# A change to a kernel

A Trainium2 kernel in Tile. Each change is traced through the code before it is run; then its result is given, and at the end why.

## The inputs

From the reference program:

~~~python
D_MODEL = 1024
BATCH = 1
SEQ = 256
DEPTH = 1
POOL_WINDOWS = (2, 4, 8, 16)
POOL_GROUPS = len(POOL_WINDOWS)
POOL_WIDTH = D_MODEL // 2
POOL_GROUP_DIM = POOL_WIDTH // POOL_GROUPS
ATTN_HEADS = 8
HEAD_DIM = 64
ATTN_WIDTH = ATTN_HEADS * HEAD_DIM
MOBA_BLOCK = 256
MOBA_TOPK = 3
MOBA_Q_CHUNK = 64
ROPE_THETA = 500000.0
ROT_DIM = HEAD_DIM // 4
N_BRANCHES = 2
IN_PROJ_WIDTH = POOL_WIDTH + 3 * ATTN_WIDTH + N_BRANCHES * D_MODEL
PEER_HEADS = 8
PEER_NKEYS = 128
PEER_EXPERTS = PEER_NKEYS * PEER_NKEYS
PEER_QDIM = 256
PEER_HALF = PEER_QDIM // 2
PEER_TOPK = 16
PEER_TOKEN_CHUNK = 128
EPS = 1e-6
NEG = -1e30
CHUNK = 64
N_HEADS_A = 8
N_HEADS_B = 8
D_A = N_HEADS_A * HEAD_DIM
D_B = N_HEADS_B * HEAD_DIM
D_MIX = D_A + D_B
N_LEFT_CHUNKS = 8
BAND_CHUNKS = N_LEFT_CHUNKS + 1
REL_CLIP = 128
Q_BLOCK = 128
D_FF = 2816
CONV_WIDTH = 3
LN_EPS = 1e-5
DEEPNORM_ALPHA = (2.0 * DEPTH) ** 0.25
DEEPNORM_BETA = (8.0 * DEPTH) ** -0.25
PROJ_COLS = 3 * D_A + N_HEADS_A + 3 * D_B
def setup_inputs(seed=0):
    out = dict(first_inputs(seed))
    for name, value in second_inputs(seed + 1).items():
        if name != "x":
            out[name + "_2"] = value
    return out
def setup_inputs(seed=0):
    import zlib
    import numpy as np
    out = dict(_drawn_inputs(seed))
    spreads = {}
    factors = {'b_ada': 4.549,
     'norm_mix_g': 8.0,
     'pool_scale': 3.049,
     'norm_ffn_g': 18.483,
     'norm_final_g': 2.731,
     'b_forget_2': 37.784,
     'rel_bias_2': 3.541,
     'ln1_b_2': 2.828,
     'conv_b_2': 6.493,
     'ln2_b_2': 2.839}
    for name, (base, spread) in spreads.items():
        noise = np.random.default_rng([zlib.crc32(name.encode()), seed]).standard_normal(out[name].shape)
        drawn = base * np.exp(spread * noise) if base else spread * noise
        out[name] = __import__('jax').numpy.asarray(drawn.astype(out[name].dtype))
    for name, factor in factors.items():
        out[name] = (out[name] * factor).astype(out[name].dtype)
    return out
~~~

## The kernel

This version passes the check below. Parts that the changes do not touch are left out, as marked.

~~~python
from contextlib import ExitStack
import concourse.bass as bass
import concourse.tile as tile
from concourse import mybir
from concourse._compat import with_exitstack
F32 = mybir.dt.float32
F32R = mybir.dt.float32r
I32 = mybir.dt.int32
U32 = mybir.dt.uint32
AF = mybir.ActivationFunctionType
OP = mybir.AluOpType
AX = mybir.AxisListType
T, D = 256, 1024
KC = D // 128
NKEY = 128
NH, K = 8, 16
BIG = 1e30
EPS = 1e-6
LN_EPS = 1e-5
ALPHA = 2.0 ** 0.25
D_FF = 2816
FC = D_FF // 128
class Weights:
    def __init__(self, nc, pool, blocks, raw_ahead, split_ahead):
        self.nc, self.pool, self.blocks = nc, pool, blocks
        self.raw_ahead, self.split_ahead = raw_ahead, split_ahead
        self.raw, self.parts, self.ring, self.n_raw, self.n_split = {}, {}, set(), 0, 0
        self.elsewhere = set()
        self.limit, self.queue = len(blocks), nc.sync
    def _tile(self, i, tag, dt, bufs):
        a, b = self.blocks[i][1]
        t = self.pool.tile([128, 1056], dt, tag=tag, name=tag, bufs=bufs)
        return t[:, :a * b].rearrange("p (a b) -> p a b", a=a)
    def _split(self, i):
        raw = self.raw[i]
        if not self.blocks[i][2]:
            self.parts[i] = raw
            return
        hi = self._tile(i, "hi", F32R, self.split_ahead)
        lo = self._tile(i, "lo", F32R, self.split_ahead)
        self.nc.scalar.copy(hi, raw)
        self.nc.vector.tensor_tensor(lo, raw, hi.bitcast(F32), op=OP.subtract)
        self.parts[i] = (hi, lo)
        self.ring.discard(i)
    def place(self, i, t):
        a, b = self.blocks[i][1]
        self.raw[i] = t[:, :a * b].rearrange("p (a b) -> p a b", a=a)
        self.queue.dma_start(self.raw[i], self.blocks[i][0])
    def prefetch(self, upto=None):
        upto = min(len(self.blocks) if upto is None else upto, self.limit)
        while self.n_raw < upto and (self.n_raw in self.elsewhere or len(self.ring) < self.raw_ahead):
            i = self.n_raw
            if i not in self.elsewhere:
                self.raw[i] = self._tile(i, "raw", F32, self.raw_ahead)
                self.queue.dma_start(self.raw[i], self.blocks[i][0])
                self.ring.add(i)
            self.n_raw += 1
    def ensure(self, first, upto):
        self.ring = {i for i in self.ring if i >= first}
        self.prefetch()
        while self.n_split < min(upto, self.n_raw):
            self._split(self.n_split)
            self.n_split += 1
            self.prefetch()
    def get(self, i, ahead=None):
        self.ensure(i, i + (ahead or self.split_ahead))
        return self.parts.pop(i)
class Steps:
    def __init__(self, *gens):
        self.gens = list(gens)
    def run(self, n=1):
        for _ in range(n):
            while self.gens:
                try:
                    next(self.gens[0])
                    break
                except StopIteration:
                    self.gens.pop(0)
    def drain(self):
        while self.gens:
            self.run()
@with_exitstack
def fused_blocks_kernel(ctx: ExitStack, tc: tile.TileContext, a, out: bass.AP):
    nc = tc.nc
    ctx.enter_context(tc.manual_schedule())
    const = ctx.enter_context(tc.tile_pool(name="const", bufs=1))
    big = ctx.enter_context(tc.tile_pool(name="big", bufs=1))
    wpool = ctx.enter_context(tc.tile_pool(name="wpool", bufs=1))
    ps = ctx.enter_context(tc.tile_pool(name="ps", bufs=1, space=bass.MemoryType.PSUM))
    def slot(tag, name, dt=F32):
        return big.tile([128, 2064 if tag in "CD" else 2048], dt, tag=tag, name=name)[:, 0:2048]
    def slot3(tag, name, a_, dt=F32):
        return slot(tag, name, dt).rearrange("p (a b) -> p a b", a=a_)
    mm_pool = []
    def open_mm():
        mm_es = ExitStack()
        mm_pool[:] = [mm_es, mm_es.enter_context(tc.tile_pool(name="mm", bufs=2, space=bass.MemoryType.PSUM))]
    def close_mm():
        mm_pool[0].close()
    def mm_tile():
        return mm_pool[1].tile([128, 512], F32, tag="mm", name="mm")
    def aux_tile(name="aux"):
        return ps.tile([128, 512], F32, tag="aux", name=name, bufs=2)
    def mm3(o, lh, ll, rh, rl, first, last):
        nc.tensor.matmul(o, lh, rh, start=first, stop=False)
        nc.tensor.matmul(o, lh, rl, start=False, stop=False)
        nc.tensor.matmul(o, ll, rh, start=False, stop=last)
    def keep_clock(o, x, n):
        for _ in range(n):
            nc.tensor.matmul(o, x[:, 0, 0:128], x[:, 0:2, :], start=True, stop=True)
    def split(hi, lo, src):
        nc.scalar.copy(hi, src)
        nc.vector.tensor_tensor(lo, src, hi.bitcast(F32), op=OP.subtract)
    blocks, W = [], {}
    def block(src, shape, do_split=True):
        blocks.append((src, shape, do_split))
        return len(blocks) - 1
    def cols(key, w, c0, n):
        src = w[:, c0:c0 + n].rearrange("(k p) f -> p k f", p=128)
        W[key] = [block(src[:, k:k + 4], (4, n)) for k in range(0, w.shape[0] // 128, 4)]
    def add_dot(n):
        W["dot", n] = block(a["w_ada_t"][n * 128:(n + 1) * 128].rearrange("p (o f) -> p o f", o=1), (1, 1024), False)
    def add_ada(g, kc, half):
        c0 = g * 2048 + half * 1024
        W["ada", g, kc, half] = block(a["w_ada"][0][kc * 128:(kc + 1) * 128, c0:c0 + 1024]
                                      .rearrange("p (o f) -> p o f", o=2), (2, 512), False)
    def in_block(j, g):
        src = a["w_in"][0][g * 512:(g + 1) * 512, j * 256:(j + 1) * 256].rearrange("(k p) f -> p k f", p=128)
        W.setdefault(("in", j), []).append(block(src, (4, 256)))
    FIRST, ADA_STEPS = (2, 3, 4, 5, 6, 7), (2, 2)
# ... lines 131 to 162 left out
            for kc in (2 * j - 2, 2 * j - 1):
                W["down", kc] = block(w_down[kc * 128:(kc + 1) * 128].rearrange("p (o f) -> p o f", o=1), (1, 1024))
    ws = Weights(nc, wpool, blocks, 7, 6)
    wq_blocks = [i for j in range(8) for i in W["wq", j]]
    WQ_SLOTS = {"G": 4, "K": 14, "J": 6, "I": 2}
    IN_SLOTS = {'A': [(0, 0), (0, 1)]}
    ws.elsewhere = {wq_blocks[first + n] for first in WQ_SLOTS.values() for n in range(2)}
    ws.elsewhere |= {W["in", j][g] for slot_blocks in IN_SLOTS.values() for j, g in slot_blocks}
    def place(tag):
        first = WQ_SLOTS[tag]
        t = slot3(tag, "wq" + tag, 2)
        for n in range(2):
            ws.place(wq_blocks[first + n], t[:, n])
    side, ada_side = [Steps()], [Steps()]
    def ends(outs, i, kc, n):
        return kc == 0 and i == 0, kc == n - 1 and i == len(outs) - 1
    def token_major(key, acts, outs, steps=(1, 1), shared=True, evac=None):
        n = len(W[key]) * 4
        for g, i in enumerate(W[key]):
            w = ws.get(i)
            for t, o in enumerate(outs):
                ts = slice(t * 128, (t + 1) * 128)
                for k in range(4):
                    kc = 4 * g + k
                    h, l = acts(kc)
                    mm3(o, h[:, ts], l[:, ts], w[0][:, k, :], w[1][:, k, :], *(ends(outs, t, kc, n) if shared else (kc == 0, kc == n - 1)))
            if evac and i == W[key][-1]:
                evac()
            ada_side[0].run(ADA_STEPS[g])
            side[0].run(steps[g])
    def feature_major(key, acts, outs, steps=(1, 1), evac=None):
        n = len(W[key]) * 4
        for g, i in enumerate(W[key]):
            w = ws.get(i)
            for f, o in enumerate(outs):
                fs = slice(f * 128, (f + 1) * 128)
                for k in range(4):
                    kc = 4 * g + k
                    h, l = acts(kc)
                    mm3(o, w[0][:, k, fs], w[1][:, k, fs], h, l, *ends(outs, f, kc, n))
            if evac and i == W[key][-1]:
                evac()
            ada_side[0].run(ADA_STEPS[g])
            side[0].run(steps[g])
    def parts(hi, lo):
        return lambda kc: (hi[:, kc, :], lo[:, kc, :])
    def halves(o):
        return [o[:, 0:256], o[:, 256:512]]
    def pair3(o):
        return o.rearrange("p (c t) -> p c t", c=2)
    c_col = const.tile([128, 2, KC], F32, name="c_col")
    nc.sync.dma_start(c_col[:, 0], a["c_t"])
    ada_buf = slot3("A", "ada_buf", 2)
    c_all, ada_out = ada_buf[:, 0], ada_buf[:, 1]
    nc.sync.dma_start(c_all, a["c"].to_broadcast([128, D]))
    xT = slot3("B", "xT", KC)
    nc.sync.dma_start(xT, a["x_t"])
    vcol = const.tile([128, 76], F32, name="vcol")
    nc.sync.dma_start(vcol, a["cols1"])
    ws.prefetch(6)
    ident = const.tile([128, 128], F32, name="ident")
    nc.scalar.dma_start(ident, a["ident"])
    es = ExitStack()
    tmp = es.enter_context(tc.tile_pool(name="tmp1", bufs=2))
    pp = es.enter_context(tc.tile_pool(name="pp1", bufs=1, space=bass.MemoryType.PSUM))
    open_mm()
    ones = const.tile([128, 128], F32, name="ones")
    nc.vector.memset(ones, 1.0)
    eps_t = const.tile([128, 2], F32, name="eps_t")
    nc.vector.memset(eps_t[:, 0:1], EPS)
    nc.vector.memset(eps_t[:, 1:2], LN_EPS)
    nc.scalar.activation(ada_out, c_all, AF.Sigmoid)
    nc.vector.tensor_tensor(c_all, c_all, ada_out, op=OP.mult)
    nc.scalar.activation(c_col[:, 1], c_col[:, 0], AF.Sigmoid)
    G_MIX, P_SCALE, G_FFN, G_FIN = 48, 56, 60, 68
    modc = const.tile([128, 48], F32, name="modc")
    def square_sums(o, sq, dcs):
        for dc in dcs:
            for t in range(2):
                nc.tensor.matmul(o[:, t:t + 1], sq[:, dc, t * 128:(t + 1) * 128], ones[:, 0:1],
                                 start=dc == 0 and t == 0, stop=dc == KC - 1 and t == 1)
    def rstd_rows(o, rstd):
        nc.scalar.activation(rstd, o[:, 0:2], AF.Sqrt, bias=eps_t[:, 0:1], scale=1.0 / D)
        nc.vector.reciprocal(rstd, rstd)
        rows = o[:, 128:384]
        for t in range(2):
            nc.tensor.matmul(rows[:, t * 128:(t + 1) * 128], rstd[:, t:t + 1].to_broadcast([128, 128]), ident,
                             start=t == 0, stop=t == 1)
        return rows
    TILES = (slice(0, 128), slice(128, 384))
    def softmax(tmp, negs):
        sums = []
        for neg in negs:
            st = tmp.tile([128, 4], F32, tag="mnsm", name="mnsm", bufs=4)
            mn, sm = st[:, 0:2], st[:, 2:4]
            for i, s in enumerate(TILES):
                nc.vector.tensor_reduce(mn[:, i:i + 1], neg[:, s], axis=AX.X, op=OP.min)
            for i, s in enumerate(TILES):
                nc.scalar.activation(neg[:, s], neg[:, s], AF.Exp, bias=mn[:, i:i + 1], scale=-1.0,
                                     accum_out=sm[:, i:i + 1])
            sums.append(sm)
        for eng, neg, sm in zip((nc.gpsimd, nc.vector), negs, sums):
            nc.vector.reciprocal(sm, sm)
            for i, s in enumerate(TILES):
                eng.tensor_scalar(neg[:, s], neg[:, s], sm[:, i:i + 1], None, op0=OP.mult)
    def attention(pp, tmp, qT, kT, v, finish_logits, y_hi, y_lo, pairs=range(4), y_bufs=1):
        p, pts = {}, {}
        def scores(c):
            sc = [pp.tile([128, 512], F32, tag="s", name="sc", bufs=2)[:, 0:384] for _ in range(2)]
            for o, ts, ks in ((TILES[0], slice(0, 128), slice(0, 128)), (TILES[1], slice(128, 256), slice(0, 256))):
                for b in range(2):
                    r = slice(64 * b, 64 * b + 64)
                    nc.tensor.matmul(sc[b][:, o], qT[r, c, ts], kT[r, c, ks], start=True, stop=True)
            p[c] = [tmp.tile([128, 384], F32, tag="p", name="p", bufs=4) for _ in range(2)]
            for b in range(2):
                finish_logits(2 * c + b, p[c][b], sc[b])
            softmax(tmp, p[c])
        def transposes(c):
            pts[c] = []
            for x in p.pop(c):
                pt = pp.tile([128, 512], F32, tag="s", name="pt", bufs=2)[:, 0:384]
                for n in range(3):
                    nc.tensor.transpose(pt[:, n * 128:(n + 1) * 128], x[:, n * 128:(n + 1) * 128], ident)
                pts[c].append(tmp.tile([128, 384], F32, tag="pts", name="pts", bufs=2))
                nc.scalar.copy(pts[c][-1], pt)
        def values(c):
            yp = pp.tile([128, 256], F32, tag="y", name="yp", bufs=y_bufs)
            w = pts.pop(c)
            for o, kt, ps_ in ((slice(0, 256), 0, slice(0, 256)), (slice(128, 256), 1, slice(256, 384))):
                for b in range(2):
                    r = slice(64 * b, 64 * b + 64)
                    nc.tensor.matmul(yp[r, o], v[:, kt, (2 * c + b) * 64:(2 * c + b + 1) * 64], w[b][:, ps_],
                                     start=kt == 0, stop=kt == 1, tile_position=(0, 64 * b))
            split(y_hi[:, c, :], y_lo[:, c, :], yp)
        a_, b_, c_, d_ = pairs
        for steps in (((scores, a_),), ((scores, b_),), ((transposes, a_),), ((values, a_),), ((scores, c_),),
                      ((transposes, b_),), ((values, b_), (scores, d_)), ((transposes, c_),), ((values, c_),),
                      ((transposes, d_),), ((values, d_),)):
            for f, c in steps:
                f(c)
            yield
    sq = slot3("E", "sq", KC)
    rstd = const.tile([128, 2], F32, name="rstd")
    nc.scalar.activation(sq, xT, AF.Square)
    xn = slot3("F", "xn", KC)
    def mod_dot(n):
        w = ws.get(W["dot", n], 1)
        nc.vector.scalar_tensor_tensor(ada_out, w[:, 0], 1.0, c_all, op0=OP.mult, op1=OP.mult, accum_out=modc[:, n:n + 1])
    mod_row = {}
    def modulation():
        for g in (1, 2):
            mp = pp.tile([128, 512], F32, tag="o", name="mp")
            for kc in range(KC):
                for half in range(2):
                    w = ws.get(W["ada", g, kc, half])
                    for n in range(2):
                        j = 2 * half + n
                        nc.tensor.matmul(mp[32 * j:32 * j + 32, :], c_rep[:, kc, :], w[:, n, :],
                                         start=kc == 0, stop=kc == KC - 1, tile_position=(0, 32 * j))
                    if (kc, half) == (KC - 1, 1):
                        mod_row[g] = tmp.tile([128, 512], F32, tag="modrow", name="modrow", bufs=1)
                        nc.vector.tensor_copy(mod_row[g], mp)
                    if (g, kc, half) == (2, 1, 0):
                        mod_columns(1)
                    yield
    def mod_columns(g):
        mt = aux_tile("mt")
        for b in range(4):
            nc.tensor.transpose(mt[:, b * 128:(b + 1) * 128], mod_row[g][:, b * 128:(b + 1) * 128], ident)
        v = mt.rearrange("p (b j r) -> p j b r", b=4, j=4)[:, :, :, 0]
        s = slice(16 * g, 16 * g + 16)
        nc.vector.tensor_tensor(modc[:, s].rearrange("p (j b) -> p j b", j=4), v,
                                vcol[:, s].rearrange("p (j b) -> p j b", j=4), op=OP.add)
    A1 = const.tile([128, KC], F32, name="A1")
    def subtract(lo, full, hi):
        nc.vector.tensor_tensor(lo, full, hi.bitcast(F32), op=OP.subtract)
    def affine_split(his, los, fulls, srcs, scales, biases, between=None):
        last = None
        for hi, lo, f, src, scale, bias in zip(his, los, fulls, srcs, scales, biases):
            nc.scalar.activation(hi, src, AF.Identity, bias=bias, scale=scale)
            nc.vector.tensor_scalar(f, src, scale, bias, op0=OP.mult, op1=OP.add)
            if last:
                subtract(*last)
            last = (lo, f, hi)
            if between:
                next(between, None)
        subtract(*last)
    def blocks_of(t):
        return [t[:, kc, :] for kc in range(KC)]
    def columns(t, c0=0):
        return [t[:, c0 + kc:c0 + kc + 1] for kc in range(KC)]
    hh, hl = slot3("C", "hh", KC, F32R), slot3("D", "hl", KC, F32R)
    full = (tmp.tile([128, 256], F32, tag="mtmp", name="mtmp", bufs=2) for _ in range(KC))
    qk = slot3("G", "qk", 8)
    qT, kT = qk[:, 0:4, :], qk[:, 4:8, :]
    uv = slot3("H", "uv", 4)
    utok, vtok = uv[:, 0:2, :], uv[:, 2:4, :]
    h_parts = parts(hh, hl)
    first_ps = [mm_tile(), mm_tile()] + [pp.tile([128, 512], F32, tag=tag, name="first_ps", bufs=bufs)
                                         for tag, bufs in (("o", 1), ("y", 1), ("s", 2), ("s", 2))]
    raws, turned = slot3("E", "qk_raw", 4), slot3("F", "qk_turned", 4)
    def turn(n):
        for i, k in ((0, 8), (8, 0)):
            dst, src = (t[:, n:n + 2].rearrange("(b p) j f -> b p j f", b=2) for t in (turned, raws))
            eng = (nc.gpsimd, nc.scalar)[i // 8]
            for b in range(2):
                eng.dma_start(dst[b, i:i + 8], src[b, k:k + 8])
    def rope(n):
        t, dst = pair3(turned[:, n]), qk[:, 2 * n:2 * n + 2, :]
        nc.vector.tensor_tensor(t, t, cs[:, 1:2, :].to_broadcast([128, 2, 256]), op=OP.mult)
        nc.vector.tensor_tensor(dst, pair3(raws[:, n]), cs[:, 0:1, :].to_broadcast([128, 2, 256]), op=OP.mult)
        nc.vector.tensor_tensor(dst, dst, t, op=OP.add)
    for g in range(2):
        ks = slice(4 * g, 4 * g + 4)
        for kc in range(4 * g, 4 * g + 4):
            mod_dot(8 + kc)
            mod_dot(kc)
            if kc == 2:
                sq_ps = aux_tile()
                square_sums(sq_ps, sq, range(KC))
                rs = rstd_rows(sq_ps, rstd)
            if kc in (3, 4):
                nc.vector.tensor_tensor(xn[:, ks], xT[:, ks], rs[:, None, :].to_broadcast([128, 4, 256]), op=OP.mult)
        for c0 in (4 * g, 8 + 4 * g):
            nc.vector.tensor_tensor(modc[:, c0:c0 + 4], modc[:, c0:c0 + 4], vcol[:, c0:c0 + 4], op=OP.add)
        nc.vector.scalar_tensor_tensor(A1[:, ks], modc[:, 8 + 4 * g:12 + 4 * g], 1.0,
                                       vcol[:, G_MIX + 4 * g:G_MIX + 4 * g + 4], op0=OP.add, op1=OP.mult)
        if g == 1:
            for tag, slot_blocks in IN_SLOTS.items():
                t = slot3(tag, "w_in" + tag, 2)
                for n, (j, half) in enumerate(slot_blocks):
                    ws.place(W["in", j][half], t[:, n])
        affine_split(blocks_of(hh)[ks], blocks_of(hl)[ks], full, blocks_of(xn)[ks], columns(A1)[ks], columns(modc)[ks],
                     (ws.ensure(W["in", FIRST[0]][g], W["in", FIRST[0]][g] + n) for n in (0, 0, 1, 1)))
        if g == 0:
            rope_c = slot("J", "rope_c")
            cs = rope_c[:, 0:512].rearrange("p (a b) -> p a b", a=2)
            nc.scalar.dma_start(cs, a["rope"])
        if g == 1:
            nc.gpsimd.memset(turned, 0.0)
            nc.vector.tensor_tensor(c_col[:, 0], c_col[:, 0], c_col[:, 1], op=OP.mult)
            c_rep = tmp.tile([128, KC, 32], F32, name="c_rep", bufs=1)
            nc.vector.tensor_copy(c_rep, c_col[:, 0, :, None].to_broadcast([128, KC, 32]))
        for j, o in zip(FIRST, first_ps):
            w = ws.get(W["in", j][g])
            for i, oi in enumerate(halves(o)):
                for k in range(4):
                    kc = 4 * g + k
                    h, l = h_parts(kc)
                    if j < 6:
                        fs = slice(i * 128, (i + 1) * 128)
                        mm3(oi, w[0][:, k, fs], w[1][:, k, fs], h, l, *ends(halves(o), i, kc, KC))
                    else:
                        ts = slice(i * 128, (i + 1) * 128)
                        mm3(oi, h[:, ts], l[:, ts], w[0][:, k, :], w[1][:, k, :], *ends(halves(o), i, kc, KC))
            if g == 0 and j == FIRST[-1]:
                keep_clock(aux_tile(), hh, 14)
            if g == 1:
                if j in (5, 7):
                    for n in range(2):
                        rope(j - 5 + n)
                if j < 6:
                    nc.scalar.activation(raws[:, j - 2], o, AF.Copy, scale=-0.125 if j < 4 else 1.0)
                    if j in (3, 5):
                        turn(j - 3)
                else:
                    nc.scalar.copy(vtok[:, :, (j - 6) * 256:(j - 5) * 256], pair3(o))
    cmask = const.tile([128, 384], F32, name="cmask")
    nc.sync.dma_start(cmask, a["cmask"])
    pool_c = slot("K", "pool_c")
    band, pw = (pool_c[:, c].rearrange("p (g f) -> p g f", g=4) for c in (slice(0, 1536), slice(1536, 2048)))
    nc.sync.dma_start(band, a["band"])
# ... lines 435 to 438 left out
    def token_block(j, dst):
        o = mm_tile()
        token_major(("in", j), h_parts, halves(o))
        c0 = (j % 2) * 256
        nc.scalar.copy(dst[:, :, c0:c0 + 256], pair3(o))
    def causal_logits(h, neg, sc):
        nc.vector.tensor_tensor(neg, sc, cmask, op=OP.add)
    def two_parts(tag, name):
        t = slot3(tag, name, 8, F32R)
        return t[:, 0:4, :], t[:, 4:8, :]
    yh, yl = two_parts("I", "y_moba")
    poh, pol = two_parts("J", "y_pool")
    def pool_steps():
        df = {}
        for i in range(5):
            if i > 0:
                g = i - 1
                o = aux_tile("pl2")
                nc.tensor.matmul(o[:, :256], pw[:, g, :], df[g], start=True, stop=True)
                m = tmp.tile([128, 256], F32, tag="pm", name="pm")
                nc.scalar.activation(m, o[:, :256], AF.Copy, scale=vcol[:, P_SCALE + g:P_SCALE + g + 1])
                split(poh[:, g, :], pol[:, g, :], m)
            if i < 4:
                gs = slice(i * 128, (i + 1) * 128)
                o = aux_tile("pl")
                nc.tensor.matmul(o[:, 0:256], utok[:, 0, gs], band[:, i, 0:256], start=True, stop=False)
                nc.tensor.matmul(o[:, 128:256], utok[:, 1, gs], band[:, i, 256:384], start=False, stop=True)
                df[i] = tmp.tile([128, 256], F32, tag="df", name="df")
# ... lines 467 to 472 left out
    for j in range(8, 16):
        o = mm_tile()
        fc, b = (2 * (j - 8)) % 8, (j - 8) // 4
        def evac():
            if j == 11:
                nc.scalar.activation(gate[0][:, 0:6], gate[0][:, 0:6], AF.Sigmoid)
            nc.scalar.activation(gate[b][:, fc:fc + 2, :], pair3(o), AF.Copy if j < 11 else AF.Sigmoid)
        feature_major(("in", j), h_parts, halves(o), evac=evac)
    side[0].drain()
    warm = const.tile([128, 1], F32, name="warm")
    nc.scalar.activation(warm, eps_t[:, 0:1], AF.Sqrt)
    mh, ml = slot3("H", "mh", KC, F32R), slot3("A", "ml", KC, F32R)
    for j in range(4):
        m = []
        for n, (key, y) in enumerate((("bp", parts(poh, pol)), ("ba", parts(yh, yl)))):
            o = mm_tile()
            feature_major((key, j), y, halves(o))
            t = tmp.tile([128, 2, 256], F32, tag=("rtmp", "qraw")[n], name=f"m{n}")
# ... lines 491 to 497 left out
    A2 = const.tile([128, KC], F32, name="A2")
# ... lines 499 to 501 left out
    xah, xal = (big.tile([128, KC, 258], F32R, tag=tag, name=name) for tag, name in (("C", "xah"), ("D", "xal")))
    for n in range(2):
        split(xah[:, :, 256 + n], xal[:, :, 256 + n], shift2)
    sq_ps = aux_tile("sq_ps2")
    for j in range(4):
        o = mm_tile()
        feature_major(("out", j), parts(mh, ml), halves(o))
        if j < 2:
# ... lines 510 to 521 left out
    rs = const.tile([128, 256], F32, name="rs")
# ... lines 523 to 526 left out
    pp = es.enter_context(tc.tile_pool(name="pp2", bufs=1, space=bass.MemoryType.PSUM))
    open_mm()
    kp = es.enter_context(tc.tile_pool(name="kp", bufs=2))
    iota16 = const.tile([128, 16], F32, name="iota16")
    nc.gpsimd.iota(iota16, pattern=[[1, 16]], base=0, channel_multiplier=0, allow_small_or_imprecise_dtypes=True)
    scores, experts, gsm = {}, {}, {}
    def queries(h):
        first = W["wq", h][0]
        w = [ws.get(first, 2), ws.get(first + 1, 1)]
        qv = kp.tile([128, 512], F32, tag="qv", name="qv", bufs=1)
        cq = kp.tile([128, 2], F32, tag="cq", name="cq")
        def product(f, o, kcs):
            for kc in kcs:
                wh, wl = (p[:, kc % 4, f * 128:(f + 1) * 128] for p in w[kc // 4])
                mm3(o, wh, wl, xah[:, kc, :], xal[:, kc, :], kc == 0, kc == KC - 1)
            if kc == KC - 1:
                nc.scalar.copy(cq[:, f:f + 1], o[:, 256:257])
        def shifted(f, o):
            q = qv[:, f * 256:(f + 1) * 256]
            nc.vector.tensor_tensor(q, o[:, 0:256], rs, op=OP.mult)
            nc.scalar.activation(q, q, AF.Identity, bias=cq[:, f:f + 1])
        o0 = (mm_tile() if h else aux_tile())[:, 0:258]
        product(0, o0, range(KC))
        yield
        o1 = mm_tile()[:, 0:258]
        product(1, o1, range(0, KC // 2))
        yield
# ... lines 554 to 557 left out
        yield
        sp = aux_tile("sp")
        for t in range(2):
            for f in range(2):
# ... lines 562 to 566 left out
        scores[h] = kp.tile([128, 4, 128], F32, tag="scores", name="scores", bufs=8)
        if h == 0:
            scores["first"] = sp3
        t0 = 2 if h == 0 else 0
        nc.scalar.copy(scores[h][:, t0:], sp3[:, t0:])
        yield
    def eight(lists, k0):
        for vals, idx, src in lists:
            nc.vector.max(vals[:, k0:k0 + 8], src)
        for vals, idx, src in lists:
            nc.vector.max_index(idx[:, k0:k0 + 8], vals[:, k0:k0 + 8], src)
    def replace(lists):
        for vals, idx, src in lists:
            nc.vector.match_replace(src, vals[:, 0:8], src, -3e38)
    def topk(t, h):
        s = scores["first" if (t, h) == (0, 0) else h][:, 2 * t:2 * t + 2]
        sv = kp.tile([128, 2, K], F32, tag="sv", name="sv")
        si = kp.tile([128, 2, K], U32, tag="si", name="si")
        cv = kp.tile([128, K], F32, tag="cv", name="cv")
        ci = kp.tile([128, K], U32, tag="ci", name="ci")
        lists = [(sv[:, i], si[:, i], s[:, i]) for i in range(2)]
        first = (t, h) == (0, 0)
        cand = kp.tile([128, K, K], F32, tag="cand", name="cand", bufs=1)
        flat = cand.rearrange("p a b -> p (a b)")
        sif = kp.tile([128, 2, K], F32, tag="sif", name="sif")
        def candidates(n):
            c = flat[:, 0:n * n].rearrange("p (a b) -> p a b", a=n)
            nc.vector.tensor_tensor(c, sv[:, 0, 0:n, None].to_broadcast([128, n, n]),
                                    sv[:, 1, None, 0:n].to_broadcast([128, n, n]), op=OP.add)
            nc.vector.tensor_copy(sif[:, :, 0:n], si[:, :, 0:n])
        rc = kp.tile([128, 2, K], U32, tag="rc", name="rc", bufs=1)
        rcf = kp.tile([128, 2, K], F32, tag="rcf", name="rcf", bufs=1)
        sel = kp.tile([128, 2, K], F32, tag="sel", name="sel")
        ex = kp.tile([128, K], I32, tag="ex", name="ex", bufs=3)
        experts[t, h] = ex
        def select(k0, n, bits=4):
# ... lines 603 to 608 left out
            eq = kp.tile([128, 2, n, K], F32, tag="eq", name="eq", bufs=1)[:, :, :, 0:m]
# ... lines 610 to 642 left out
        ng = kp.tile([128, 1], F32, tag="ng", name="ng")
        nc.vector.tensor_single_scalar(ng, cv[:, 0:1], -1.0, op=OP.mult)
        g = kp.tile([128, K], F32, tag="g", name="g", bufs=3)
        sm = kp.tile([128, 1], F32, tag="gs", name="gs")
# ... lines 647 to 652 left out
    def token_rows(o, src, t, c0, n):
        for i in range(n):
            nc.tensor.transpose(o[:, i * 128:(i + 1) * 128], src[:, c0 + i, t * 128:(t + 1) * 128], ident)
# ... lines 656 to 658 left out
    def gather(kind, unit, k):
        if k % 2 == 0:
            rows[kind] = slot3(tags[kind][counts[kind] % 3], kind + "rows", 2)
            counts[kind] += 1
        g = rows[kind][:, k % 2, :]
        nc.gpsimd.indirect_dma_start(out=g, out_offset=None, in_=tables[kind],
                                     in_offset=bass.IndirectOffsetOnAxis(ap=experts[unit][:, k:k + 1], axis=0))
        return g
    st = const.tile([128, 4], F32, name="st")
    def finish_tile(t, acc):
        y = slot3("F", "y_peer", 2)
        for n in range(2):
            s = slice(n * 512, (n + 1) * 512)
            x1 = aux_tile()
            token_rows(x1, xT, t, 4 * n, 4)
            nc.vector.tensor_tensor(y[:, 0, s], acc[:, s], gate2[:, s], op=OP.mult)
# ... lines 675 to 685 left out
        for n in range(2):
            o = aux_tile()
            for i in range(4):
                nc.tensor.transpose(o[:, i * 128:(i + 1) * 128], xin[:, t, (4 * n + i) * 128:(4 * n + i + 1) * 128], ident)
# ... lines 690 to 708 left out
    h2rows = pp.tile([128, 1024], F32, tag="h2", name="h2rows")
# ... lines 710 to 714 left out
    dot = kp.tile([128, 1024], F32, tag="dot", name="dot", bufs=1)
    more_queries = Steps(*(queries(h) for h in range(1, NH)))
    units = [(t, h) for t in range(2) for h in range(NH)]
    HK = K // 2
    runs = [(unit, half) for unit in units for half in range(2)]
    wgts = {}
    act = None
    for n, run in enumerate(runs + [None]):
        prev = runs[n - 1] if n else None
        if run:
            unit, half = run
            after = units[n // 2 + 1] if n // 2 + 1 < len(units) else None
            if half == 0:
                act = kp.tile([128, K], F32, tag="act", name="act")
                if after and n:
                    next_topk = Steps(topk(*after))
            if n == 14:
                ws.ensure(first_in2, first_in2 + 2)
                close_mm()
                pp_rows = es.enter_context(tc.tile_pool(name="pp_rows", bufs=1, space=bass.MemoryType.PSUM))
                h2rows_1 = pp_rows.tile([128, 1024], F32, name="h2rows_1")
                token_rows(h2rows_1, h2T, 1, 0, KC)
            if run == ((1, 0), 0):
                h2rows = h2rows_1
        if n == 12:
            xin = slot3("L", "xin", 2)
            gates = slot3("K", "gates", 2)
            gate2, gfin = gates[:, 0], gates[:, 1]
            for dst, src in ((gate2, modc[:, 40:48]), (gfin, vcol[:, G_FIN:G_FIN + 8])):
                for c in range(0, KC, 4):
                    o = aux_tile()
                    for i in range(4):
                        nc.tensor.transpose(o[:, i * 128:(i + 1) * 128],
                                            src[:, c + i:c + i + 1].to_broadcast([128, 128]), ident)
                    nc.scalar.copy(dst[:, c * 128:(c + 4) * 128], o)
        if prev and prev[0][1] == 0 and prev[1] == 0:
            acc = pp.tile([128, 1024], F32, tag=("acc", "h2")[prev[0][0]], name="acc")
        for k in range(HK):
            if run:
                u = ahead.pop(0) if ahead else gather("u", unit, half * HK + k)
            if prev:
                v = gather("v", prev[0], prev[1] * HK + k)
            if run:
                nc.vector.scalar_tensor_tensor(dot, u, 1.0, h2rows, op0=OP.mult, op1=OP.mult,
                                               accum_out=act[:, half * HK + k:half * HK + k + 1])
            if n == 0 or k % 2:
                more_queries.run(1 if n == 0 else 1)
            if n == 0 and k == 7:
                ws.ensure(wq_blocks[2], wq_blocks[8])
            if n == 0 and k == 6:
                next_topk.gens.append(topk(0, 1))
            next_topk.run(1 if n == 0 else 1 if n == 1 else 1)
            if prev:
                dg = kp.tile([128, 128], F32, tag="dg", name="dg", bufs=3)
                nc.scalar.activation(dg, ident, AF.Copy, scale=wgts[prev][:, k:k + 1])
                for c in range(2):
                    s = slice(c * 512, (c + 1) * 512)
                    nc.tensor.matmul(acc[:, s], dg, v[:, s], start=prev == ((prev[0][0], 0), 0) and k == 0,
                                     stop=prev == ((prev[0][0], NH - 1), 1) and k == HK - 1)
        if not run:
            ws.limit, ws.queue = len(blocks), nc.gpsimd
            ws.prefetch()
            ws.queue = nc.sync
        if run:
            if half == 1:
                next_topk.drain()
            w = kp.tile([128, HK], F32, tag="wgt", name="wgt")
            ks = slice(half * HK, (half + 1) * HK)
            nc.scalar.activation(w, act[:, ks], AF.Gelu)
            nc.vector.tensor_tensor(w, w, gsm[unit][:, ks], op=OP.mult)
            wgts[run] = w
        if n == len(runs) - 1:
            nc.scalar.activation(warm, eps_t[:, 0:1], AF.Sqrt)
        if prev == ((0, NH - 1), 1):
            xh, xl = slot3("C", "xh", KC, F32R), slot3("D", "xl", KC, F32R)
            next_topk.gens.append(finish_tile(0, acc))
    vab = slot3("H", "vab", 4)
    va, vb = vab[:, 0:2], vab[:, 2:4]
    x_parts = parts(xh, xl)
    vb_ps = pp.tile([128, 1024], F32, tag="acc", name="vb_ps")
    vb_blocks = [W["in2", c0] for c0 in in2_order[0:2]]
    ws.ensure(first_in2, first_in2 + 4)
    vb_w = [[ws.parts.pop(i) for i in b] for b in vb_blocks]
    def band_values(t):
        ts = slice(t * 128, (t + 1) * 128)
        for n in range(2):
            o = vb_ps[:, n * 512 + t * 256:n * 512 + (t + 1) * 256]
            for kc in range(KC):
                (h, l), (wh, wl) = x_parts(kc), (p[:, kc % 4, :] for p in vb_w[n][kc // 4])
                mm3(o, h[:, ts], l[:, ts], wh, wl, kc == 0 and t == 0, kc == KC - 1 and t == 1)
    finish = Steps(finish_tile(1, acc))
    finish.run(2)
    band_values(0)
    finish.drain()
    ws.ensure(first_in2, first_in2 + 6)
    band_values(1)
    for n in range(2):
        nc.scalar.copy(vb[:, :, n * 256:(n + 1) * 256], pair3(vb_ps[:, n * 512:(n + 1) * 512]))
    es.close()
    es = ExitStack()
    pp = es.enter_context(tc.tile_pool(name="pp3", bufs=1, space=bass.MemoryType.PSUM))
    open_mm()
    fp = es.enter_context(tc.tile_pool(name="fp", bufs=2))
    biases = [slot(tag, "bias")[:, :1536].rearrange("p (h s) -> p h s", h=4) for tag in "AF"]
    for i in range(2):
        nc.sync.dma_start(biases[i], a["bias"][:, 4 * i:4 * i + 4])
        for c in (64, 320):
            nc.gpsimd.memset(biases[i][0:64, :, c:c + 64], -BIG)
    tri = fp.tile([128, 128], F32, name="tri", bufs=1)
    nc.sync.dma_start(tri, a["tri"])
    bfg = fp.tile([128, 8], F32, name="bfg", bufs=1)
    nc.sync.dma_start(bfg, a["b_forget_2"].to_broadcast([128, 8]))
    col2 = const.tile([128, 192], F32, name="col2")
    nc.sync.dma_start(col2, a["cols2"])
    ccol = col2[:, 0:176].rearrange("p (a b) -> p a b", a=4)
    g_ln, b_ln = col2[:, 176:184], col2[:, 184:192]
    qka = slot3("E", "qka", 8)
    qkb = slot3("G", "qkb", 8)
    yah, yal = two_parts("I", "y_fox")
    ybh, ybl = two_parts("J", "y_band")
    ftok = fp.tile([128, 2, 8], F32, name="ftok", bufs=1)
    lf = fp.tile([128, 2, 8], F32, name="lf", bufs=1)
    ncum = fp.tile([128, 2, 8], F32, name="ncum", bufs=1)
    def features2(c0, dst, scale, steps=(0, 0)):
        o = mm_tile()
        feature_major(("in2", c0), x_parts, halves(o), steps,
                      evac=lambda: nc.scalar.activation(dst, pair3(o), AF.Copy, scale=scale))
    def tokens2(c0, dst, steps=(0, 0)):
        o = mm_tile()
        token_major(("in2", c0), x_parts, halves(o), steps, evac=lambda: nc.scalar.copy(dst, pair3(o)))
    def fox_logits(h, neg, sc):
        for i, c in enumerate(TILES):
            nc.vector.scalar_tensor_tensor(neg[:, c], sc[:, c], ncum[:, i, h:h + 1], decay[:, h, c], op0=OP.add, op1=OP.add)
    def band_logits(h, neg, sc):
        nc.vector.tensor_tensor(neg, sc, biases[h // 4][:, h % 4], op=OP.subtract)
    band_steps = attention(pp, fp, qkb[:, 0:4], qkb[:, 4:8], vb, band_logits, ybh, ybl, y_bufs=2)
    side[0] = Steps(band_steps)
    features2(1544, qkb[:, 0:2], -0.125)
    features2(2056, qkb[:, 4:6], 1.0, (0, 0))
    features2(1800, qkb[:, 2:4], -0.125, (1, 1))
    features2(2312, qkb[:, 6:8], 1.0, (1, 1))
    os_ = [mm_tile(), mm_tile()]
    def evac():
        for t in range(2):
            nc.vector.tensor_tensor(ftok[:, t], os_[t][:, 256:264], bfg, op=OP.add)
            (nc.scalar.copy, nc.vector.tensor_copy)[t](va[:, t, 256:512], os_[t][:, 0:256])
    token_major(("in2", 1280), x_parts, [o[:, 0:264] for o in os_], (1, 1), shared=False, evac=evac)
    sp_ = fp.tile([128, 2, 8], F32, name="sp_", bufs=1)
    nc.vector.scalar_tensor_tensor(sp_, ftok, -1.0, ftok, op0=OP.mult, op1=OP.max)
    nc.scalar.activation(sp_, sp_, AF.Exp, scale=-1.0)
    nc.scalar.activation(sp_, sp_, AF.Ln, bias=1.0)
    nc.vector.scalar_tensor_tensor(lf, ftok, 0.0, sp_, op0=OP.min, op1=OP.subtract)
    features2(256, qka[:, 2:4], -0.125, (1, 1))
    o = aux_tile("cum")
    nc.tensor.matmul(o[:, 0:8], tri, lf[:, 0], start=True, stop=True)
    nc.tensor.matmul(o[:, 8:16], ones, lf[:, 0], start=True, stop=False)
    nc.tensor.matmul(o[:, 8:16], tri, lf[:, 1], start=False, stop=True)
    nc.scalar.activation(ncum, o[:, 0:16].rearrange("p (t h) -> p t h", t=2), AF.Copy, scale=-1.0)
    o = aux_tile("cum_rows")
    nc.tensor.matmul(o[0:8, 0:128], lf[:, 0], tri, start=True, stop=True)
    nc.tensor.matmul(o[0:8, 128:256], lf[:, 0], ones, start=True, stop=False)
    nc.tensor.matmul(o[0:8, 128:256], lf[:, 1], tri, start=False, stop=True)
    cum_rows = fp.tile([8, 256], F32, name="cum_rows", bufs=1)
    nc.scalar.copy(cum_rows, o[0:8, 0:256])
    dr = es.enter_context(tc.tile_pool(name="dr", bufs=1, space=bass.MemoryType.DRAM))
    cum_dram = dr.tile([8, 256], F32, name="cum_dram")
    nc.sync.dma_start(cum_dram, cum_rows)
    decay = fp.tile([128, 8, 384], F32, name="decay", bufs=1)
    nc.sync.dma_start(decay[:, :, 0:128], cum_dram[None, :, 0:128].to_broadcast([128, 8, 128]))
    nc.sync.dma_start(decay[:, :, 128:384], cum_dram[None, :, :].to_broadcast([128, 8, 256]))
    for h in (4, 6, 0, 2):
        nc.gpsimd.tensor_tensor(decay[:, h:h + 2], decay[:, h:h + 2], cmask[:, None, :].to_broadcast([128, 2, 384]), op=OP.add)
    features2(768, qka[:, 6:8], 1.0, (1, 1))
    side[0].gens += [attention(pp, fp, qka[:, 0:4], qka[:, 4:8], va, fox_logits, yah, yal, pairs=(2, 3, 0, 1), y_bufs=2)]
    features2(0, qka[:, 0:2], -0.125, (1, 1))
    features2(512, qka[:, 4:6], 1.0, (1, 1))
    tokens2(1024, va[:, :, 0:256], (1, 1))
    lnp = [slot3(tag, f"ln{i}", 2) for i, tag in enumerate(("K", "B"))]
    for i, (g, b) in enumerate((("ln1_g_2", "ln1_b_2"), ("ln2_g_2", "ln2_b_2"))):
        nc.sync.dma_start(lnp[i][:, 0], a[g].to_broadcast([128, D]))
        nc.sync.dma_start(lnp[i][:, 1], a[b].to_broadcast([128, D]))
    mixed = [[aux_tile(), aux_tile()], [mm_tile(), mm_tile()]]
    def out2(g, j, t, w, y, order):
        ts = slice(t * 128, (t + 1) * 128)
        for k in order:
            h, l = y(k)
            mm3(mixed[t][j // 2][:, (j % 2) * 256:(j % 2 + 1) * 256], h[:, ts], l[:, ts], w[0][:, k, :], w[1][:, k, :],
                g == 1 and j % 2 == 0 and k == 0, g == 0 and j % 2 == 1 and k == 1)
    for j in range(4):
        w = ws.get(W["out2", 1, j])
        for t in range(2):
            out2(1, j, t, w, parts(ybh, ybl), (0, 1, 2, 3))
            side[0].run()
    side[0].drain()
    def row_stats(fp, bs):
        mv = fp.tile([128, 4], F32, tag="mv", name="mv")
        nc.vector.bn_aggr(mv[:, 0:2], bs.rearrange("p a b -> p (a b)"))
        nc.scalar.activation(mv[:, 2:3], mv[:, 1:2], AF.Sqrt, bias=eps_t[:, 1:2])
        return mv
    r1 = slot3("E", "r1", 2)
    xm = slot3("H", "xm", 2)
    xh2, xl2 = slot3("C", "xh2", KC, F32R), slot3("D", "xl2", KC, F32R)
    bs = fp.tile([128, 2, 2, 6], F32, name="bs", bufs=1)
    nc.scalar.activation(warm, eps_t[:, 0:1], AF.Sqrt)
    col_halves = [slice(n * 512, (n + 1) * 512) for n in range(2)]
    def residual(r, x, o, t, n, bs):
        s = col_halves[n]
        nc.vector.scalar_tensor_tensor(r[:, t, s], x[:, t, s], ALPHA, o, op0=OP.mult, op1=OP.add)
        nc.vector.bn_stats(bs[:, t, n], r[:, t, s])
    def to_features(t, n, o):
        ts = slice(t * 128, (t + 1) * 128)
        for k in range(4):
            nc.tensor.transpose(o[:, k * 128:(k + 1) * 128], xm[:, t, (4 * n + k) * 128:(4 * n + k + 1) * 128], ident)
        return lambda: split(xh2[:, 4 * n:4 * n + 4, ts], xl2[:, 4 * n:4 * n + 4, ts], o.rearrange("p (k t) -> p k t", k=4))
    def layer_norm(dst, r, t, mv, gb, n, between=None):
        s = col_halves[n]
        nc.vector.scalar_tensor_tensor(dst[:, t, s], r[:, t, s], mv[:, 0:1], gb[:, 0, s], op0=OP.subtract, op1=OP.mult)
        if between:
            between()
        if n == 0:
            nc.vector.reciprocal(mv[:, 2:3], mv[:, 2:3])
        nc.vector.scalar_tensor_tensor(dst[:, t, s], dst[:, t, s], mv[:, 2:3], gb[:, 1, s], op0=OP.mult, op1=OP.add)
    def norm_columns(mv):
        nc.vector.reciprocal(mv[:, 2:3], mv[:, 2:3])
        nc.vector.scalar_tensor_tensor(mv[:, 3:4], mv[:, 0:1], -1.0, mv[:, 2:3], op0=OP.mult, op1=OP.mult)
    def layer_norm_gpsimd(dst, r, t, mv, gb, n):
        s = col_halves[n]
        nc.scalar.activation(dst[:, t, s], r[:, t, s], AF.Identity, bias=mv[:, 3:4], scale=mv[:, 2:3])
        nc.gpsimd.tensor_tensor(dst[:, t, s], dst[:, t, s], gb[:, 0, s], op=OP.mult)
        nc.gpsimd.tensor_tensor(dst[:, t, s], dst[:, t, s], gb[:, 1, s], op=OP.add)
    def layer_norm_vector(dst, r, t, mv, gb, n):
        s = col_halves[n]
        nc.vector.scalar_tensor_tensor(dst[:, t, s], r[:, t, s], mv[:, 0:1], gb[:, 0, s], op0=OP.subtract, op1=OP.mult)
        nc.vector.scalar_tensor_tensor(dst[:, t, s], dst[:, t, s], mv[:, 2:3], gb[:, 1, s], op0=OP.mult, op1=OP.add)
    i0 = W["out2", 0, 0]
    w = [ws.get(i0 + j, 6 - j) for j in range(4)]
    y_parts = parts(yah, yal)
    for j in range(4):
        out2(0, j, 0, w[j], y_parts, (2, 3))
    for j in range(4):
        out2(0, j, 0, w[j], y_parts, (0, 1))
        if j % 2:
            residual(r1, xin, mixed[0][j // 2], 0, j // 2, bs)
    mv = row_stats(fp, bs[:, 0])
    norm_columns(mv)
    layer_norm_gpsimd(xm, r1, 0, mv, lnp[0], 1)
    layer_norm_vector(xm, r1, 0, mv, lnp[0], 0)
    for j in range(4):
        out2(0, j, 1, w[j], y_parts, (2, 3, 0, 1))
        if j % 2:
            residual(r1, xin, mixed[1][j // 2], 1, j // 2, bs)
        if j > 1:
            finish_split = to_features(0, j - 2, pp.tile([128, 512], F32, tag="s", name="x0T", bufs=2))
            if j == 2:
                finish_split()
    keep_clock(pp.tile([128, 512], F32, tag="y", name="unread", bufs=2), yah, 14)
    mv = row_stats(fp, bs[:, 1])
    layer_norm(xm, r1, 1, mv, lnp[0], 0, finish_split)
    splits = [to_features(1, 0, aux_tile())]
    layer_norm(xm, r1, 1, mv, lnp[0], 1)
    splits.append(to_features(1, 1, aux_tile()))
    for finish_split in splits:
        finish_split()
    close_mm()
    es.close()
    es = ExitStack()
    pp = es.enter_context(tc.tile_pool(name="pp4", bufs=1, space=bass.MemoryType.PSUM))
    open_mm()
    fp = es.enter_context(tc.tile_pool(name="fp4", bufs=2))
    down = [[pp.tile([128, 512], F32, tag=f"down{t}{n}", name=f"down{t}{n}") for n in range(2)] for t in range(2)]
    def conv(o, c, tag):
        u = fp.tile([128, 2, 256], F32, tag=tag, name=tag)
        for f in range(2):
            src, dst = o[:, f * 256:(f + 1) * 256], u[:, f, :]
            nc.scalar.activation(dst, src, AF.Identity, bias=ccol[:, 3, c + f:c + f + 1],
                                 scale=ccol[:, 2, c + f:c + f + 1])
            for n in (1, 2):
                nc.vector.scalar_tensor_tensor(dst[:, n:], src[:, :256 - n], ccol[:, 2 - n, c + f:c + f + 1],
                                               dst[:, n:], op0=OP.mult, op1=OP.add)
        return u
# ... lines 995 to 997 left out
    bs = fp.tile([128, 2, 2, 6], F32, name="bs", bufs=1)
    y = {}
    def down_proj(kc, w, tiles=(0, 1), column_halves=(0, 1)):
        yh_, yl_ = y[kc // 2]
        for t in tiles:
            ts = slice((kc % 2) * 256 + t * 128, (kc % 2) * 256 + (t + 1) * 128)
            for n in column_halves:
                ns = slice(n * 512, (n + 1) * 512)
                mm3(down[t][n], yh_[:, ts], yl_[:, ts], w[0][:, 0, ns], w[1][:, 0, ns], kc == 0, kc == FC - 1)
    for j in range(FC // 2 + 1):
        us = []
        if j < FC // 2:
            for part in range(2):
                o = mm_tile()
                feature_major(("up", j, part), x2_parts, halves(o))
                us.append(conv(o, part * FC + 2 * j, f"u{part}"))
# ... lines 1014 to 1035 left out
        if j < FC // 2:
            nc.scalar.activation(us[1], us[1], AF.Gelu_apprx_tanh)
            nc.vector.tensor_tensor(us[0], us[0], us[1], op=OP.mult)
            y[j] = [fp.tile([128, 512], F32R, tag=n, name=n) for n in ("yh", "yl")]
# ... lines 1040 to 1042 left out
_NAMES = ["c", "w_ada", "w_in", "pool_w", "w_branch_pool", "w_branch_attn", "w_out", "peer_wq", "peer_u", "peer_v", "w_in_2", "b_forget_2", "w_out_2", "ln1_g_2", "ln1_b_2", "w_up_2",
# ... lines 1044 to 1071 left out
def kernel(**inputs):
# ... lines 1073 to 1093 left out
    aps = {n: nc.dram_tensor(f"in_{n}_dram", v.shape, _mybir.dt.from_np(v.dtype), kind="ExternalInput").ap()
           for n, v in arrays.items()}
    o = nc.dram_tensor("out_0_dram", (1, T, D), _mybir.dt.from_np(np.dtype("float32")), kind="ExternalOutput").ap()
# ... lines 1097 to 1101 left out
~~~

## The check

Each version is built for the chip and then run in the instruction-level simulator with its race detector on. The run must end, and the outputs must be finite and agree with the reference within bounds. A version can fail by a data race, a semaphore race, a deadlock, NaN or inf, wrong values, a read of memory that it has not written, or a refusal by the build. The simulator fills memory that was never written with NaN and refuses most reads of bytes that still belong to an earlier tile. Tile gives a tile its slot at its first write; tiles of one tag take their slots in the order in which the code first writes them, while other ready work may be reordered; a deadlock over slots is found when the kernel is built.

## Change 1, to the kernel above

~~~diff
--- before.py
+++ after.py
@@ -295,8 +295,8 @@
                                      start=kt == 0, stop=kt == 1, tile_position=(0, 64 * b))
             split(y_hi[:, c, :], y_lo[:, c, :], yp)
         a_, b_, c_, d_ = pairs
-        for steps in (((scores, a_),), ((scores, b_),), ((transposes, a_),), ((values, a_),), ((scores, c_),),
-                      ((transposes, b_),), ((values, b_), (scores, d_)), ((transposes, c_),), ((values, c_),),
+        for steps in (((scores, a_),), ((scores, b_),), ((transposes, a_),), ((values, a_), (scores, c_)),
+                      ((transposes, b_),), ((values, b_),), ((transposes, c_), (scores, d_)), ((values, c_),), (),
                       ((transposes, d_),), ((values, d_),)):
             for f, c in steps:
                 f(c)
@@ -853,7 +853,7 @@
     features2(2056, qkb[:, 4:6], 1.0, (0, 0))
     features2(1800, qkb[:, 2:4], -0.125, (1, 1))
     features2(2312, qkb[:, 6:8], 1.0, (1, 1))
-    os_ = [mm_tile(), mm_tile()]
+    os_ = [aux_tile(), aux_tile()]
     def evac():
         for t in range(2):
             nc.vector.tensor_tensor(ftok[:, t], os_[t][:, 256:264], bfg, op=OP.add)
~~~

### Trace

1. The diff.
 - Hunk 1 alters the step table in `attention`. `scores(c_)` joins `values(a_)`, `values(b_)` stands alone, `scores(d_)` joins `transposes(c_)`, and an empty `()` follows `values(c_)`. It touches tags "s" (2 PSUM banks), "p" (4), "pts" (2), "y" (1 or 2) and "mnsm" (4), for all callers.
 - Hunk 2 takes the `os_` pair from `aux_tile()` (pool `ps`, tag "aux", bufs=2) in place of `mm_tile()`. Both are [128, 512] F32.

2. Trip count. The old table has 11 entries. The new one is Sa; Sb; Ta; Va+Sc; Tb; Vb; Tc+Sd; Vc; (); Td; Vd, also 11. `for f, c in steps` over `()` does nothing, then yields. Old against new positions: Sc 5→4, Tb 6→5, Vb 7→6, Sd 7→7, Tc 8→7, Vc 9→8; Td and Vd stay at 10 and 11. Nothing moves later, so no slot reuse placed by the caller after a given step can now overtake a read by this generator. What remains is whether the earlier items find their inputs.

3. Do the rotating tags still close? "p": Sa and Sb fill 4, Ta is the last reader of a's pair, then Sc takes those two. Tb reads b at step 5, and Sd takes b's pair at 7. "pts": Ta fills 2, Va reads them at 4, Tb refills at 5, Vb reads at 6, Tc refills at 7, Vc reads at 8, Td refills at 10. Each refill is written after the last read in code. Had Tc+Sd come before Vb, two slots would not do; `((values, b_),)` stands before it.

4. "s": at step 7 Tc uses two `pt` tiles, each ended by `nc.scalar.copy(pts[c][-1], pt)`, and only then does Sd open two `sc` tiles, read by `finish_logits`. At step 4 Sc follows Va, while Ta's `pt` tiles were copied out at step 3. "y" is opened and read by `split` inside one `values`, so bufs=1 also suffices. "mnsm" uses two per scores call out of 4. No cycle.

5. Band calls: does Sc now read `qkb` too soon? 1544 and 2056 run no steps. 1800 with (1, 1) runs Sa and Sb. 2312 runs Ta at g=0 and Va+Sc at g=1. Sc reads `qkb[2]` (from 1800) and `kT[2]` = `qkb[6]`, which 2312 itself writes. This is the tight place: in `feature_major`, `if evac and i == W[key][-1]: evac()` comes before `side[0].run(steps[g])`. The w_in_2 product has 8 k-chunks, two blocks, so the evac is issued at g=1 ahead of Sc, and Tile orders the read after it. `band_logits` reads `biases`, loaded and memset earlier; `vb` is complete.

6. The rest of band: 1280 runs Tb, Vb; 256 runs Tc+Sd, Vc; 768 runs (), Td; 0 at g=0 runs Vd. Sd reads `qkb[3]` and `qkb[7]`, both written. At g=1 of 0 the generator ends and fox starts.

7. Fox, pairs (2, 3, 0, 1). S2 at features2(0) g=1 reads `qka[2]` from 256 and `qka[6]` from 768. 512 runs S3 and T2. tokens2(1024) g=0 runs V2+S0: S0 needs `qka[0]` (from 0) and `qka[4]` (from 512), both evacuated. V2 reads `va` columns 256:384, written by the 1280 evac. g=1 runs T3. The out2 loop gives 8 runs for the remaining six: V3, T0+S1, V0, (), T1, V1. V0 reads `va` columns 0:128, evacuated in tokens2. `decay` and `ncum` precede all of it.

8. The first attention's call is in left-out lines. Its q, k and v are produced by the `FIRST` loop: `rope` runs for n=0..3 by j=7, and `vtok` is copied at j=6, 7. An earlier Sc therefore lacks no input.

9. Hunk 2: can "aux" be short of slots? `finish.drain()` ends the earlier aux users. Between `os_` and its evac the one side step, Tb, opens only "s" in PSUM. Both aux slots are held by `os_` until `evac` reads them; the next aux tile is "cum", after features2(256). Then "cum_rows", then the two in `mixed[0]`. Order of first writes is os_[0], os_[1], cum, cum_rows, mixed: no wait on a later release.

10. Bank rules: [128, 264] F32 is 1056 bytes of a 2048-byte bank, and each of the pair has its own bank. `shared=False` gives each tile start at kc=0, so, as the Trainium skill says of the first matmul in a group, the bank's written bits are cleared there and old aux contents are not added. ScalarE and VectorE may read PSUM; Tile serializes same-bank accesses of two engines within one tile. No pool grows.

11. Weighing: no step leaves a fault. The riskiest new access is Sc reading `qkb[:, 6]` in the same call that writes it, closed by the evac placed before `side[0].run`. The forecast is that the version passes, with the left-out call sites as residual doubt.

Verdict before the run: it passes the check (chance of passing: 94 in 100).

### Result

The version passed the check. It also gave the right result on a Trainium2 chip.

## Why change 1 passed

A near version read memory that it had not written, or went out of bounds:

~~~text
RuntimeError: Attempt to read data for sbuf tensor qkb_7146 (id: 1192) accessed memory that's potentially conflicting with
  - vrows_6930 (line 91, id: 1162)
~~~

From that version to this one:

~~~diff
--- before.py
+++ after.py
@@ -851,5 +851,5 @@
     side[0] = Steps(band_steps)
     features2(1544, qkb[:, 0:2], -0.125)
-    features2(2056, qkb[:, 4:6], 1.0, (0, 1))
+    features2(2056, qkb[:, 4:6], 1.0, (0, 0))
     features2(1800, qkb[:, 2:4], -0.125, (1, 1))
     features2(2312, qkb[:, 6:8], 1.0, (1, 1))
~~~

The tightest place is pair 2's scores in the band attention. `scores(c_)` now rides in generator entry 4 with `values(a_)`, and it reads `kT[r, c, ks]`, which is `qkb[:, 6]`. Only `features2(2312, qkb[:, 6:8], ...)` writes that chunk.

With `(0, 0)` on 2056, call 1800 runs entries 1 and 2, and 2312 runs entry 3 at g=0 and entry 4 at g=1. In `feature_major` the line `if evac and i == W[key][-1]:` calls `evac()` before `side[0].run(steps[g])`, so the copy into `qkb[:, 6:8]` precedes the read in program order.

The near version's `(0, 1)` spends entry 1 inside 2056. Entries 2 and 3 then fall in 1800, and entry 4 in 2312 at g=0, one block before the evac. Chunk 6 still holds the gathered rows, which is what the message reports: a read of `qkb` conflicting with `vrows`. It names tensors, not the instruction; by the count above, `scores(2)` is the only reader of `qkb` issued before the chunk it reads is written.

The deciding rule is from the message and the task's check: the simulator refuses most reads of bytes that still belong to an earlier tile, this one among them. The step counts come from the code. That near version's chip result is not run.

The trace in hindsight. Step 5 decided it: it counted the band entries per call and singled out "Sc reads `qkb[2]` (from 1800) and `kT[2]` = `qkb[6]`, which 2312 itself writes", closed by the evac placed before the step. The near version fails at exactly that margin of one entry. Step 8 rests on left-out lines for the first attention's call, as it says; step 5 takes the two blocks per key from a definition left out, though `vb_w[n][kc // 4]` supports it. The pass settles for the simulator the doubt about the left-out call site and the aux pair of hunk 2; the chip run separately gave a right result.

To carry over. When a step table interleaved with projections pulls a read forward, count the entries run by each call and check that the projection writing that read's chunk has issued its evac before that entry runs, down to the block within the call.
